# A change to a kernel

A Trainium2 kernel in raw Bass. Each change is traced through the code before it is run; then its result is given, and at the end why.

## The inputs

From the reference program:

~~~python
D_MODEL = 1024
BATCH = 1
SEQ = 512
DEPTH = 2
GRID_W = 64
CTX_LEN = 256
N_MIXERS = 2
N_FNET_LAYERS = (DEPTH + 1) // 2
N_RWKV_LAYERS = DEPTH // 2
N_VRES_LAYERS = N_RWKV_LAYERS - 1
FNET_GROUPS = 4
FNET_GROUP_DIM = D_MODEL // FNET_GROUPS
HEAD_SIZE = 64
N_HEADS = D_MODEL // HEAD_SIZE
D_DECAY_LORA = 64
D_AAA_LORA = 64
D_MV_LORA = 32
D_GATE_LORA = 128
N_DIRS = 2
N_EXPERTS = 16
D_EXPERT = 1024
CAPACITY_FACTOR = 2
NORM_EPS = 1e-6
LNX_EPS = 64e-5
CHUNK = 128
D_MIX = D_MODEL
GMLP_HEADS = 4
GMLP_HEAD_DIM = 64
GMLP_W = GMLP_HEADS * GMLP_HEAD_DIM
SSD_HEADS = 6
SSD_HEAD_DIM = 64
SSD_W = SSD_HEADS * SSD_HEAD_DIM
SSD_GROUPS = 2
SSD_STATE = 64
SSD_CONV = 4
SSD_XBC = SSD_W + 2 * SSD_GROUPS * SSD_STATE
MLA_HEADS = 6
MLA_NOPE = 64
MLA_ROPE = 32
MLA_V = 64
MLA_W = MLA_HEADS * MLA_V
MLA_Q_RANK = 384
MLA_KV_RANK = 256
ROPE_BASE = 10000.0
D_FF = 4 * D_MODEL
EPS = 1e-6
IN_WIDTHS = (2 * GMLP_W, SSD_W, SSD_XBC, SSD_HEADS, MLA_Q_RANK, MLA_KV_RANK, MLA_ROPE)
def setup_inputs(seed=0):
    out = dict(first_inputs(seed))
    for name, value in second_inputs(seed + 1).items():
        if name != "x":
            out[name + "_2"] = value
    return out
def setup_inputs(seed=0):
    import zlib
    import numpy as np
    out = dict(_drawn_inputs(seed))
    spreads = {}
    factors = {'ada_b': 3.055,
     'fnet_bo': 8.0,
     'rw_w1': 3.51,
     'rw_w2': 3.481,
     'rw_lnx_b': 8.0,
     'gmlp_v_norm_g_2': 8.0,
     'gmlp_b_s_2': 8.0,
     'ssd_conv_b_2': 2.832,
     'ssd_norm_g_2': 4.084,
     'mla_q_norm_g_2': 8.0,
     'mla_kv_norm_g_2': 8.0,
     'final_norm_g_2': 2.816}
    for name, (base, spread) in spreads.items():
        noise = np.random.default_rng([zlib.crc32(name.encode()), seed]).standard_normal(out[name].shape)
        drawn = base * np.exp(spread * noise) if base else spread * noise
        out[name] = __import__('jax').numpy.asarray(drawn.astype(out[name].dtype))
    for name, factor in factors.items():
        out[name] = (out[name] * factor).astype(out[name].dtype)
    return out
~~~

## The kernel

This version passes the check below. Parts that the changes do not touch are left out, as marked.

~~~python
import math
from contextlib import ExitStack
import numpy as np
import concourse.bass as bass
from concourse import mybir
F32 = mybir.dt.float32
F32R = mybir.dt.float32r
ALU = mybir.AluOpType
ACT = mybir.ActivationFunctionType
AX = mybir.AxisListType.X
P = 128
D = 1024
KT = D // P
TX, TC = 512, 256
TA = TX + TC
SEGS = ((0, TX), (TX, TC))
XSEG = ((0, TX),)
NE = 16
CAPX, CAPC = 2 * TX // NE, 2 * TC // NE
SLOT = 2048
NSLOT = 8
CH = 64
NCHX, NCHC = TX // CH, TC // CH
# ... lines 24 to 31 left out
def vec_layout():
    off, at = 0, {}
    for name, n in (
        ("norm_g", 32), ("fnet_bo", 8), ("mix", 48), ("w0", 16), ("a0", 16), ("kk", 8), ("ka", 8), ("rk", 8),
        ("lnw", 8), ("lnb", 8), ("final_g", 8), ("nmix", 16), ("nmlp", 16), ("fin2", 8), ("ada_b", 96),
        ("convw", 40), ("convb", 10), ("ssdg", 6), ("qg", 6), ("kvg", 4), ("ssdd", 6), ("c", 16), ("iop", 2), ("selc", 2),
    ):
        at[name] = off
        off += n
    return at, off
# ... lines 42 to 47 stand in the diff
        plan.append((name, src))
        plan.append((name + ".hi", None))
    def cols(name, src, width=256, add=lambda name, src: plan.append((name, src))):
        n = src.shape[1]
        for i, c in enumerate(range(0, n, width)):
            add(f"{name}.{i}", src[:, c:min(n, c + width)])
    def ada(first, last):
        for b in range(first, last):
            plan.append((f"ada.{b}", a["ada_w"][b // ADA_BLOCKS, b % ADA_BLOCKS]))
    def moe(i):
        if i == 0:
            ada(*ADA_TOPK)
        def part(nm, e):
            for r in range(2):
                for n in range(2):
                    plan.append((f"w{nm}{i}.{e}.{r}.{n}",
# ... lines 64 to 69 left out
        if i == 1:
            plan.append(("yh", None))
# ... lines 72 to 75 left out
    for n in range(4):
        plan.append((f"fwo.{n}", a["fnet_wo"][0][:, 256 * n:256 * n + 256]))
        if n == 0:
            plan.append(("router0", a["moe_router"][0]))
        ada(ADA_FO[0] + n, ADA_FO[0] + n + 1)
    ada(*ADA_M0)
    moe(0)
    plan.append(("w1", a["w1cat"]))
# ... lines 84 to 92 stand in the diff
        plan.append((f"hold.{n}", None))
    cols("wo", a["rw_wo"][0])
    plan.insert(len(plan) - 2, ("router1", a["moe_router"][1]))
    moe(1)
    for l in range(2):
        w = a["w_in_2"][l]
        for n in range(2):
            plan.append((f"i{l}.hh.{n}", None))
        cols(f"i{l}.cq", w[:, 1542:1926], add=split)
        split(f"i{l}.ckv", w[:, 1926:2182])
        split(f"i{l}.kr", a["krcat"][l])
        cols(f"i{l}.qb", a["qbcat"][l], 512)
        plan.append((f"i{l}.kvb", a["kvbcat"][l]))
        cols(f"i{l}.xbc", w[:, 896:1536], add=split)
        split(f"i{l}.v", w[:, 256:512])
        split(f"i{l}.u", w[:, 0:256])
        cols(f"i{l}.z", w[:, 512:896], add=split)
        cols(f"i{l}.wout", a["w_out_2"][l], add=split)
        for half in range(2):
            for i in range(8 * half, 8 * half + 8):
                plan.append((f"i{l}.m1.{i}", a["mlp_w1_2"][l, :, 256 * i:256 * i + 256]))
            for n in range(2):
                for r in range(4 * half, 4 * half + 4):
                    plan.append((f"i{l}.m2.{n}.{r}",
# ... lines 117 to 126 left out
def build(nc, a, out, table):
    marks = {}
    ctx = ExitStack()
    with ctx:
        def sb(name, shape):
            return ctx.enter_context(nc.sbuf_tensor(name, shape, F32))
        def semaphore(name):
            return ctx.enter_context(nc.semaphore(name))
        def both(name, shape):
            with nc.sbuf_tensor(name, shape, F32) as plain:
                pass
            return plain, ctx.enter_context(nc.sbuf_tensor(name + "_rounded", shape, F32R))
        X, X_r = both("X", [P, KT, TA])
        H, H_r = both("H", [P, KT, TA])
        ring, ring_r = both("ring", [P, NSLOT, SLOT])
# ... lines 142 to 147 left out
        eps = sb("eps", [P, 4])
        ada = sb("ada", [P, 2, 48, 2])
        csil = sb("csil", [P, KT, 32])
        small = sb("small", [P, 256])
        gsc = small[:, 80:144].rearrange("p (l n k c) -> p l n k c", l=2, n=2, c=2)
        SCRW = 22900
        scr, scr_r = both("scr", [P, SCRW])
        ps = ctx.enter_context(nc.psum_tensor("ps", [P, 8, 512], F32))
        dram = {s: nc.dram_tensor(f"st_{s}", (P, KT, TA), F32).ap() for s in STREAMS}
        values_dram = nc.dram_tensor("st_v", (TA, D), F32).ap()
        def S(off, *dims, of=scr):
            n = int(np.prod(dims))
            assert off + n <= SCRW, (off, dims)
            t = of[:, off:off + n]
            if len(dims) == 2:
                return t.rearrange("p (a b) -> p a b", b=dims[1])
            if len(dims) == 3:
                return t.rearrange("p (a b c) -> p a b c", b=dims[1], c=dims[2])
            if len(dims) == 4:
                return t.rearrange("p (a b c d) -> p a b c d", b=dims[1], c=dims[2], d=dims[3])
            return t
# ... lines 169 to 193 left out
        tensor_done, vector_done, scalar_done, pool_done = (sems[e] for e in "TVAG")
        inputs_in, constants_in, output_out = sems["const"], sems["aux"], sems["out"]
        count = dict.fromkeys(sems, 0)
        waited = {}
        def did(e, ins, name=None, by=1):
            count[e] += by
            if name is not None:
                assert name not in marks, name
                marks[name] = (e, count[e])
        def at(step):
            e, v = table.get(step, ("T", 1)) if not table else table[step]
            return sems[e], v
        def later(eng, step):
            e, v = table.get(step, ("T", 1)) if not table else table[step]
            fresh = waited.get((eng.engine, e), 0) < v
            if fresh:
                waited[eng.engine, e] = v
            return fresh
# ... lines 212 to 227 left out
        def bank(pe, key):
            while nbank[0] % 8 in pinned:
                nbank[0] += 1
            b = nbank[0] % 8
            nbank[0] += 1
            if owner[b] is not None:
                if later(pe, "free." + owner[b]):
                    pe.wait_ge(*at("free." + owner[b]))
            owner[b] = key
            marks["bank." + key] = ("bank", b)
            return ps[:, b, :]
        def tile(eng, key):
            if later(eng, key):
                eng.wait_ge(*at(key))
            return ps[:, table["bank." + key][1] if table else 0, :]
        plan = weight_plan(a)
# ... lines 244 to 247 left out
        place, before, taken = {}, {}, [(-1, None)] * NSLOT
# ... lines 249 to 258 left out
        def slot_free(eng, name):
            if before[name] is not None:
                if later(eng, release(before[name])):
                    eng.wait_ge(*at(release(before[name])))
        def split_high(act, name):
            s, (rows, cols) = place[name]
            n = rows // P * cols
            if later(act, "w." + name):
                act.wait_ge(*at("w." + name))
            slot_free(act, name + ".hi")
            did("A", act.activation(ring_r[:, place[name + ".hi"][0], 0:n], ring[:, s, 0:n], ACT.Copy).then_inc(scalar_done, 1), "wh." + name)
        def split_low(eng, name, e="V", done=vector_done):
            s, (rows, cols) = place[name]
            n = rows // P * cols
            if later(eng, "wh." + name):
                eng.wait_ge(*at("wh." + name))
            did(e, eng.tensor_tensor(ring_r[:, s, 0:n], ring[:, s, 0:n], ring_r[:, place[name + ".hi"][0], 0:n].bitcast(F32),
                                     ALU.subtract).then_inc(done, 1), "ws." + name)
        def split_weight(pe, name):
            if later(pe, "ws." + name):
                pe.wait_ge(*at("ws." + name))
            rows, cols = place[name][1]
            return [ring_r[:, place[w][0], 0:rows // P * cols].rearrange("p (k c) -> p k c", c=cols) for w in (name + ".hi", name)]
        def weight(pe, name, of=ring):
            if later(pe, "w." + name):
                pe.wait_ge(*at("w." + name))
            s, (rows, cols) = place[name]
            n = max(1, rows // P)
            if name in apart:
                return S(apart[name], n, cols)
            return of[0:min(P, rows), s, 0:n * cols].rearrange("p (k c) -> p k c", c=cols)
# ... lines 290 to 352 left out
        V, A_, T_, G_ = "V", "A", "T", "G"
        def col(name, i):
            return vec[:, VEC[name] + i:VEC[name] + i + 1]
        NEXT = {"moe0": "n1", "post": "m1", "moe1": "n20", "wout0": "n30", "mlp0": "n21", "wout1": "n31", "mlp1": "end"}
        EARLY = ["m0"] + list(NEXT.values()) if STOP is None else list(NEXT.values())[:-1]
        def residual_scalar(act, tag, segs, norm, tiles=range(KT)):
            w = sum(s[1] for s in segs)
            if norm in SQUARES:
                for m in tiles:
# ... lines 362 to 367 left out
                    if norm in HIGH:
# ... lines 369 to 372 left out
                        did(A_, act.activation(high_tile(norm, m), H[:, m, 0:TX], ACT.Copy).then_inc(scalar_done, 1), f"{HIGH[norm]}hh{m}")
# ... lines 374 to 379 left out
            for m in tiles if norm in EARLY else ():
                if later(act, f"{tag}.x{m}"):
                    act.wait_ge(*at(f"{tag}.x{m}"))
                did(A_, act.activation(H[:, m, 0:w], X[:, m, 0:w], ACT.Square).then_inc(scalar_done, 1), f"{norm}.sq{m}")
        def norm_sum(dve, norm, k, w):
# ... lines 385 to 395 left out
            did(V, dve.tensor_tensor(H[:, 0, 0:w], H[:, 0, 0:w], H[:, k, 0:w], ALU.add).then_inc(vector_done, 1))
# ... lines 397 to 399 left out
        def squares_scalar(act, tag, segs):
            w = sum(s[1] for s in segs)
            for k in range(KT) if tag not in EARLY else ():
                did(A_, act.activation(H[:, k, 0:w], X[:, k, 0:w], ACT.Square).then_inc(scalar_done, 1), f"{tag}.sq{k}")
# ... lines 404 to 444 left out
        def low_vector(dve, norm, m):
# ... lines 446 to 448 left out
            did(V, dve.tensor_tensor(H_r[:, m, 0:TX], H[:, m, 0:TX], high_tile(norm, m).bitcast(F32), ALU.subtract).then_inc(vector_done, 1), f"{t0}hl{m}")
# ... lines 450 to 460 left out
        def mean_vector(dve, norm, to, tmp=None):
# ... lines 462 to 485 left out
        def norm_tensor(pe, tag, segs):
            if later(pe, f"{tag}.sum"):
                pe.wait_ge(*at(f"{tag}.sum"))
            for s0, sn in segs:
                b = bank(pe, f"{tag}.ss{s0}")
                did(T_, pe.matmul(b[:, 0:sn], ones[:, :], H[:, 0, s0:s0 + sn], start=True, stop=True).then_inc(tensor_done, 1), f"{tag}.ss{s0}")
# ... lines 492 to 520 left out
        def three(pe, out, w, x, start, stop, rest=None):
            pe.matmul(out, w[1], x[0], start=start, stop=False)
            pe.matmul(rest or out, w[0], x[1], start=False, stop=False)
            return pe.matmul(out, w[0], x[0], start=False, stop=stop)
# ... lines 525 to 557 left out
        def ada_bias(act, b):
# ... lines 559 to 562 left out
            for j in range(2):
                did(A_, act.activation(ada[:, layer, m + j, :], t[:, 256 + 2 * j:258 + 2 * j], ACT.Identity,
                                       bias=col("ada_b", 48 * layer + m + j)).then_inc(scalar_done, 1))
# ... lines 566 to 582 left out
        def linear_tensor(pe, tag, wname, rhs, segs, ready, mtiles=8, kt=KT, between=None, behind=None):
            for m in range(mtiles):
                w = weight(pe, f"{wname}.{m // 2}")
                for s0, sn in segs:
                    b = bank(pe, f"{tag}.{m}.{s0}")
                    for k in range(kt):
                        if later(pe, ready(k)):
                            pe.wait_ge(*at(ready(k)))
                        ins = pe.matmul(b[:, 0:sn], w[:, k, (m % 2) * P:(m % 2) * P + P], rhs(k, s0, sn),
                                        start=k == 0, stop=k == kt - 1)
                    did(T_, ins.then_inc(tensor_done, 1), f"{tag}.{m}.{s0}")
                if behind and m:
                    behind(m - 1)
                if m % 2 == 1 or m == mtiles - 1:
                    marks[f"wf.{wname}.{m // 2}"] = (T_, count[T_])
                    if between:
                        between(m // 2)
# ... lines 600 to 642 left out
        def fnet_tensor(pe):
# ... lines 644 to 678 left out
            linear_tensor(pe, "fo", "fwo", lambda k, s0, sn: H[:, k, s0:s0 + sn], SEGS, lambda k: f"fy.{k}",
                          between=lambda n: ada_tensor(pe, ADA_FO[0] + n), behind=lambda k: router_part(pe, 0, k))
        def fnet_scalar(act):
            if later(act, "fz"):
                act.wait_ge(*at("fz"))
            for tt in range(6):
                for gg in range(2):
                    if gg:
                        t = tile(act, f"f1.{tt}.{gg}").rearrange("p (g c) -> p g c", c=256)
                        for lo, hi in ((0, P), (P + 1, 2 * P)):
                            did(A_, act.activation(Z[:, tt, 2:4, lo:hi], t[:, :, lo:hi], ACT.Copy).then_inc(scalar_done, 1))
# ... lines 690 to 693 left out
            for s0, sn in (SEGS[1], SEGS[0]):
# ... lines 695 to 697 left out
                for g in range(4):
                    if g % 2:
                        t = tile(act, f"f2.{g}.{s0}")
                        did(A_, act.activation(H[:, 2 * g + 1, s0 + 1:s0 + sn], t[:, sn - 1:0:-1], ACT.Copy).then_inc(scalar_done, 1))
                        did(A_, act.activation(H[:, 2 * g + 1, s0:s0 + 1], t[:, 0:1], ACT.Copy).then_inc(scalar_done, 1))
                        did(A_, act.activation(H[:, 2 * g, s0:s0 + sn], t[:, 0:sn], ACT.Copy).then_inc(scalar_done, 1), f"free.f2.{g}.{s0}")
                        act.wait_ge(*own(act, A_))
                        did(A_, act.activation(H[0:1, 2 * g + 1, s0:s0 + sn], y[32 * g:32 * g + 1, :], ACT.Copy).then_inc(scalar_done, 1))
# ... lines 706 to 711 left out
        def fnet_vector(dve):
# ... lines 713 to 715 left out
            for tt in range(6):
                t = tile(dve, f"f1.{tt}.0").rearrange("p (g c) -> p g c", c=256)
                for lo, hi in ((0, P), (P + 1, 2 * P)):
                    did(V, dve.tensor_copy(Z[:, tt, 0:2, lo:hi], t[:, :, lo:hi]).then_inc(vector_done, 1))
                did(V, dve.tensor_copy(ZH[:, tt, 0:64].rearrange("p (g c) -> p g c", c=32)[:, :, 0:1], t[:, :, P:P + 1]).then_inc(vector_done, 1),
                    f"free.f1.{tt}.0")
            for s0, sn in (SEGS[1], SEGS[0]):
                for g in (0, 2):
                    t = tile(dve, f"f2.{g}.{s0}")
                    did(V, dve.tensor_copy(H[:, 2 * g + 1, s0 + 1:s0 + sn], t[:, sn - 1:0:-1]).then_inc(vector_done, 1))
                    did(V, dve.tensor_copy(H[:, 2 * g + 1, s0:s0 + 1], t[:, 0:1]).then_inc(vector_done, 1))
                    did(V, dve.tensor_copy(H[:, 2 * g, s0:s0 + sn], t[:, 0:sn]).then_inc(vector_done, 1), f"free.f2.{g}.{s0}")
# ... lines 728 to 730 left out
                    did(V, dve.tensor_copy(H[0:1, 2 * g + 1, s0:s0 + sn], YH[1 if s0 else 0][32 * g:32 * g + 1, :]).then_inc(vector_done, 1))
# ... lines 732 to 793 left out
        def rest_low(dve, m, n):
# ... lines 795 to 798 left out
            did(V, dve.tensor_tensor(YSX_r[:, x0:x1, o], YSX[:, x0:x1, o], RHX[m % 3][:, x0:x1, :].bitcast(F32), ALU.subtract).then_inc(vector_done, 1))
            did(V, dve.tensor_tensor(YSC_r[:, c0:c1, o], YSC[:, c0:c1, o], RHC[m % 3][:, c0:c1, :].bitcast(F32), ALU.subtract).then_inc(vector_done, 1), f"rl.{m}.{n}")
        def gated_low(dve, j):
            if later(dve, f"yh.{j}"):
                dve.wait_ge(*at(f"yh.{j}"))
            did(V, dve.scalar_tensor_tensor(quarters(YSX_r[:, j, :]), quarters(YSX[:, j, :]), GC[:, j:j + 1], YHI(j).bitcast(F32),
                                            ALU.mult, ALU.subtract).then_inc(vector_done, 1), f"yl.{j}")
# ... lines 806 to 898 left out
        def experts_tensor(pe, i, gather, spread):
# ... lines 900 to 939 left out
            def second(e):
                if later(pe, f"hi{i}.{e}"):
                    pe.wait_ge(*at(f"hi{i}.{e}"))
# ... lines 943 to 1154 left out
        def moe_vector(dve, i):
# ... lines 1156 to 1161 left out
            did(V, dve.tensor_tensor(AFF[:, 0:ntt, :], t, MX[:, 0:ntt].unsqueeze(2).to_broadcast([P, ntt, NE]),
                                     ALU.subtract).then_inc(vector_done, 1), f"lg{i}")
# ... lines 1164 to 1220 left out
            def spread(part):
                for n, pre, j in spread_items(i, part):
# ... lines 1223 to 1227 left out
                    did(V, dve.scalar_tensor_tensor(ab, t[:, 0:sn], col("iop", row), ab, ALU.is_equal, ALU.mult,
                                                    accum_out=GC[:, n:n + 1]).then_inc(vector_done, 1))
                    did(V, dve.tensor_scalar(sm[:, j, :], t[:, 0:sn], col("iop", row), None, ALU.is_equal).then_inc(vector_done, 1), f"free.pb{i}.{pre}{j}")
# ... lines 1231 to 1244 left out
        def moe_pool(pool, i):
            for tt in range(6 if i == 0 else 4):
                if later(pool, f"hth{i}.{tt}"):
                    pool.wait_ge(*at(f"hth{i}.{tt}"))
                did(G_, pool.tensor_tensor(HTL[:, tt, :], HT[:, tt, :], HTH[i][tt].bitcast(F32), ALU.subtract).then_inc(pool_done, 1))
            marks[f"htl{i}"] = (G_, count[G_])
            if later(pool, f"xs{i}.3.{KT - 1}"):
                pool.wait_ge(*at(f"xs{i}.3.{KT - 1}"))
            for r in (0, 32):
# ... lines 1254 to 1259 stand in the diff
        KS = [ST[7], S(12288 + 12 * TA, TA)]
        HALF = float(math.exp(-0.5))
        order = (1, 4, 2, 3, 0, 5)
        EXP_AFTER = 2
# ... lines 1264 to 1271 stand in the diff
                for k in range(KT):
                    if later(pe, f"xj{j}.{k}"):
                        pe.wait_ge(*at(f"xj{j}.{k}"))
                    for s0, sn in jsegs(j):
                        ins = pe.matmul(banks[s0][:, 0:sn], w[:, k, :], of[:, k, s0:s0 + sn], start=k == 0, stop=k == KT - 1)
                        if k == KT - 1:
                            did(T_, ins.then_inc(tensor_done, 1), f"{tag}.{s0}")
                    if between:
                        between(k)
# ... lines 1281 to 1286 stand in the diff
                    for s0, sn in SEGS:
                        if later(pe, "free.lw.0"):
                            pe.wait_ge(*at("free.lw.0"))
                        if later(pe, "free.lw.512"):
                            pe.wait_ge(*at("free.lw.512"))
                        b = bank(pe, f"zw{d}.{m}.{s0}")
# ... lines 1293 to 1299 stand in the diff
                    pe.wait_ge(*at(f"ksq.{m}"))
# ... lines 1301 to 1322 stand in the diff
                            pe.wait_ge(*at("free.la.0"))
                        if later(pe, "free.la.512"):
                            pe.wait_ge(*at("free.la.512"))
# ... lines 1326 to 1346 stand in the diff
            down("lg", "g1", 5, None, XX)
            w = weight(pe, "g2")
            for m in range(KT):
# ... lines 1350 to 1353 left out
            marks["wf.g2"] = (T_, count[T_])
        def shifted(eng, e, done, k):
            def sub(out_, a_, b_):
                did(e, eng.tensor_tensor(out_, a_, b_, ALU.subtract).then_inc(done, 1))
# ... lines 1358 to 1361 left out
            h, to = H[:, k, :], XX[:, k, :]
# ... lines 1363 to 1375 left out
            if k < 4:
                sub(to[:, TX + 1:TA], h[:, TX:TA - 1], h[:, TX + 1:TA])
                neg(to[:, TX:TX + 1], h[:, TX:TX + 1])
            else:
                sub(to[:, TX:TA - 1], h[:, TX + 1:TA], h[:, TX:TA - 1])
                neg(to[:, TA - 1:TA], h[:, TA - 1:TA])
            marks[f"xx.{k}"] = (e, count[e])
        XX_POOL = (0, 1, 2, 3)
        def rw_vector(dve):
            def first_mix(k):
                j = order[0]
                if later(dve, f"xx.{k}"):
                    dve.wait_ge(*at(f"xx.{k}"))
                did(V, dve.scalar_tensor_tensor(XJ[:, k, :], XX[:, k, :], col("mix", 8 * j + k), H[:, k, :],
                                                ALU.mult, ALU.add).then_inc(vector_done, 1), f"xj{j}.{k}")
            first_mix(0)
            first_mix(1)
            for k in range(4, KT):
                shifted(dve, V, vector_done, k)
# ... lines 1395 to 1400 stand in the diff
                if n and j != 5:
                    if later(dve, f"xjfree{order[n - 1]}"):
                        dve.wait_ge(*at(f"xjfree{order[n - 1]}"))
                w = TX if j in (0, 5) else TA
# ... lines 1405 to 1421 stand in the diff
                if later(dve, f"ks.{m}"):
                    dve.wait_ge(*at(f"ks.{m}"))
                if m:
# ... lines 1425 to 1436 left out
                for d, AS in ((0, AS0), (1, AS1)):
                    did(V, dve.tensor_scalar(ST[3 + d], AS, col("ka", m), small[:, 32 + m:33 + m], ALU.mult, ALU.add).then_inc(vector_done, 1))
# ... lines 1439 to 1442 left out
                    dve.wait_ge(*at(f"rn.{m}"))
                did(V, dve.scalar_tensor_tensor(ST[0], KS[m % 2], col("kk", m), RN, ALU.mult, ALU.mult).then_inc(vector_done, 1))
                dve.wait_ge(*own(dve, V))
# ... lines 1446 to 1453 stand in the diff
            did(V, dve.memset(EPX[0][:, :, 0:1], 1.0).then_inc(vector_done, 1))
            did(V, dve.memset(EPX[1][:, :, CH:CH + 1], 1.0).then_inc(vector_done, 1))
            if later(dve, "wkvc"):
                dve.wait_ge(*at("wkvc"))
            dve.wait_ge(*own(dve, V))
            first_step = next(units())
            for un in first_step:
                chunk_scan(dve, *un)
                chunk_tildes(dve, *un)
            chunk_begin(dve, *first_step[0])
            if later(dve, "wf.g1"):
                dve.wait_ge(*at("wf.g1"))
            chunk_begin(dve, *first_step[1])
        def stored(stream, m, s, w):
            return dram[stream][:, m, 0:w], ST[s][:, 0:w]
        def rw_scalar(act):
            def store_decay(n):
# ... lines 1471 to 1473 left out
                did(f"sa{n % 4}", act.dma_start(*stored(f"lw{d}", m, n % 4, TA)).then_inc(sems[f"sa{n % 4}"], 16), f"s.lw{d}.{m}", by=16)
            def store_keys(m):
                if later(act, f"kout.{m}"):
                    act.wait_ge(*at(f"kout.{m}"))
                for s, stream in enumerate(("kk", "kka0", "kka1", "kd0", "kd1")):
                    did(f"sa{s}", act.dma_start(*stored(stream, m, s, TA)).then_inc(sems[f"sa{s}"], 16), f"s.{stream}.{m}", by=16)
            def lora(tag, row, func, segs):
                for s0, sn in segs:
# ... lines 1482 to 1487 stand in the diff
                    s = n % 4
                    if n >= 4:
                        if later(act, f"s.lw{(n - 4) // KT}.{(n - 4) % KT}"):
                            act.wait_ge(*at(f"s.lw{(n - 4) // KT}.{(n - 4) % KT}"))
                    for s0, sn in SEGS:
                        t = tile(act, f"zw{d}.{m}.{s0}")
                        did(A_, act.activation(ST[s][:, s0:s0 + sn], t[:, 0:sn], ACT.Sigmoid, bias=col("w0", 8 * d + m)).then_inc(scalar_done, 1), f"free.zw{d}.{m}.{s0}")
# ... lines 1495 to 1501 stand in the diff
                        act.wait_ge(*at(f"kout.{m - 2}"))
                for s0, sn in SEGS:
                    t = tile(act, f"k.{m}.{s0}")
# ... lines 1505 to 1507 left out
                if m:
                    for step in [f"kn.{m - 1}.{s0}" for s0, _ in SEGS]:
                        if later(act, step):
                            act.wait_ge(*at(step))
                did(A_, act.activation(SQ, KS[m % 2], ACT.Square, scale=col("kk", m)).then_inc(scalar_done, 1), f"ksq.{m}")
                if m:
# ... lines 1514 to 1519 stand in the diff
                for s0, sn in SEGS:
# ... lines 1521 to 1526 stand in the diff
            if later(act, f"s.kd0.{KT - 1}"):
                act.wait_ge(*at(f"s.kd0.{KT - 1}"))
            if later(act, f"s.kka1.{KT - 1}"):
# ... lines 1530 to 1535 left out
            first_step = next(units())
            for tag in ("v", "r", "g"):
                if tag == "g":
                    chunk_evict(act, *first_step[0])
                    chunk_evict(act, *first_step[1])
                    lora("lg", 0, ACT.Sigmoid, XSEG)
                for m in range(KT):
# ... lines 1543 to 1547 left out
                        t = tile(act, f"v.{m // 2}.{tt}")
                        did(A_, act.activation(ST[s][:, 256 * (tt % 3):256 * (tt % 3) + 256], t[:, 0:256], ACT.Copy).then_inc(scalar_done, 1), f"free.v.{m // 2}.{tt}")
                    if tag != "v":
                        t = tile(act, f"{tag}.{m}.0")
# ... lines 1552 to 1557 stand in the diff
        def rw_pool(pool):
            for k in XX_POOL:
                shifted(pool, G_, pool_done, k)
            def store(stream, m, s, w, after):
# ... lines 1562 to 1564 left out
            for n in range(1, 2 * KT, 2):
                d, m = divmod(n, KT)
                store(f"lw{d}", m, n % 4, TA, f"lw{d}.{m}")
            def store_values(m):
# ... lines 1569 to 1571 left out
                did(f"st{m % 4}", pool.dma_start(values_dram.rearrange("(t p) f -> p t f", p=P)[:, 3 * h:3 * h + 3, 256 * n:256 * n + 256],
                                                 ST[m % 4][:, 0:TA].rearrange("p (t f) -> p t f", f=256)).then_inc(sems[f"st{m % 4}"], 16), f"s.v.{m}", by=16)
# ... lines 1574 to 1651 left out
        def chunk_streams(d, img):
            lo, hi, every = slice(0, 64), slice(64, 128), slice(0, 128)
# ... lines 1654 to 1799 left out
        def wkv_vector(dve):
# ... lines 1801 to 1813 left out
            def update(un, l):
                u, d, c, img, first = un
                for g in range(2):
                    t = pairs(tile(dve, f"P{u}.{l}.{g}"))
                    x = XI[d][:, 4 * g:4 * g + 4, :]
                    x0 = NM[d][0][:, 4 * g:4 * g + 4, :] if l == 1 else x
                    did(V, dve.tensor_tensor(x, t, x0, ALU.add).then_inc(vector_done, 1), f"xi{u}.{l}.{g}")
                    marks[f"free.P{u}.{l}.{g}"] = (V, count[V])
                if l < LEVELS - 1:
                    dve.wait_ge(*own(dve, V))
                    for g in range(2):
                        did(V, dve.transpose(flat(XT[d][:, 4 * g:4 * g + 4, :]),
                                             flat(XI[d][:, 4 * g:4 * g + 4, :])).then_inc(vector_done, 1), f"xt{u}.{l}.{g}")
# ... lines 1827 to 1874 left out
        def wkv_tensor(pe):
# ... lines 1876 to 1889 left out
            def update(pair, l):
                for u, d, c, img, first in pair:
                    x = NM[d][0] if l == 1 else XI[d]
                    for g in range(2):
                        b = bank(pe, f"P{u}.{l}.{g}")
                        if later(pe, f"free.G{u}.{l}.{g}"):
                            pe.wait_ge(*at(f"free.G{u}.{l}.{g}"))
                        if later(pe, f"xi{u}.{l - 1}.{g}"):
                            pe.wait_ge(*at(f"xi{u}.{l - 1}.{g}"))
                        for j, q, o in each(g):
                            ins = pe.matmul(b[rows(q), o], GT[d][rows(q), j, :], x[rows(q), j, :],
                                            start=True, stop=True)
                        did(T_, ins.then_inc(tensor_done, 1), f"P{u}.{l}.{g}")
# ... lines 1903 to 2037 left out
        def post_vector(dve):
            def bonus(m):
# ... lines 2040 to 2043 left out
                did(V, dve.scalar_tensor_tensor(POK[m][0], POK[m][1], col("rk", m), POK[m][0], ALU.mult, ALU.mult).then_inc(vector_done, 1), f"bs.{m}")
# ... lines 2045 to 2047 left out
            for m in range(KT):
# ... lines 2049 to 2059 left out
                did(V, dve.scalar_tensor_tensor(t, t, col("lnw", m), POB[m % 2], ALU.mult, ALU.add).then_inc(vector_done, 1), f"yb.{m}")
# ... lines 2061 to 2063 left out
                did(V, dve.scalar_tensor_tensor(YA[:, m, :], t, col("lnb", m), POV[m][1], ALU.add, ALU.mult).then_inc(vector_done, 1), f"yo.{m}")
# ... lines 2065 to 2088 left out
        def post_tensor(pe):
            def one(key, matrix, src, after):
# ... lines 2091 to 2093 left out
                did(T_, pe.matmul(b, matrix, src, start=True, stop=True).then_inc(tensor_done, 1), key)
# ... lines 2095 to 2342 left out
        def mla_vector(dve, l):
# ... lines 2344 to 2380 left out
            for k in range(KT) if l == 0 else ():
                did(V, dve.scalar_tensor_tensor(X[:, k, 0:TX], X[:, k, 0:TX], col("final_g", k), RMS1, ALU.mult, ALU.mult).then_inc(vector_done, 1))
# ... lines 2383 to 2434 left out
        def mix_split_low(dve, l, ks):
            for k in ks:
                if later(dve, f"i{l}.mh{k}"):
                    dve.wait_ge(*at(f"i{l}.mh{k}"))
                did(V, dve.tensor_tensor(halves(MIX_r[:, k, :]), halves(MIX[:, k, :]), mix_high(k).bitcast(F32), ALU.subtract).then_inc(vector_done, 1), f"i{l}.ml{k}")
# ... lines 2440 to 2564 left out
        def wout_tensor(pe, l):
            t0 = f"i{l}."
            first, last = (5, 6, 7, 0, 1), (2, 3, 4)
            banks = {}
# ... lines 2569 to 2598 left out
        def mix_scalar(act, l):
# ... lines 2600 to 2608 left out
            for m in range(5):
                if later(act, f"free.{t0}xbc{m}"):
                    act.wait_ge(*at(f"free.{t0}xbc{m}"))
                did(A_, act.activation(XBC[:, m, :], TB[:, m % 2, :], ACT.Identity, scale=col("convw", 20 * l + 15 + m),
                                       bias=col("convb", 5 * l + m)).then_inc(scalar_done, 1), f"{t0}cl{m}")
# ... lines 2614 to 2665 left out
            if later(act, f"{t0}mix"):
                act.wait_ge(*at(f"{t0}mix"))
            mix_split_high(act, l, (2, 3, 4))
            split_high(act, f"{t0}wout.3")
        def mix_vector(dve, l):
# ... lines 2671 to 2725 left out
            a2 = AC2[:, 0, :].rearrange("p (c h) -> p c h", h=6)
            did(V, dve.tensor_tensor(DEC[:, 0, :].rearrange("p (c h) -> p c h", h=6), ends, a2, ALU.subtract).then_inc(vector_done, 1))
            did(V, dve.tensor_copy(DEC[:, 1, :].rearrange("p (c h) -> p c h", h=6), ends).then_inc(vector_done, 1), f"{t0}dc")
            for h in range(6):
                for c in range(4):
                    did(V, dve.tensor_scalar(WW[:, h, c * P:c * P + P], ABS[:, h, c * P:c * P + P],
                                             AC2[:, 0, 6 * c + h:6 * c + h + 1], 0.0, ALU.subtract, ALU.min).then_inc(vector_done, 1))
# ... lines 2733 to 2792 left out
            for m in range(3):
# ... lines 2794 to 2804 left out
                did(V, dve.scalar_tensor_tensor(y, XBC[:, m, :], col("ssdd", 3 * l + m), y, ALU.mult, ALU.add).then_inc(vector_done, 1))
# ... lines 2806 to 2852 left out
        def high_weights(act, l, j):
# ... lines 2854 to 2857 left out
            if j >= 2:
                if later(act, "wf." + slots[j - 2][4]):
                    act.wait_ge(*at("wf." + slots[j - 2][4]))
            did(A_, act.activation(WHI[j % 2], ring[:, place[name][0], :], ACT.Copy).then_inc(scalar_done, 1), f"wh.{name}")
        def low_weights(dve, l, j):
# ... lines 2863 to 2866 left out
            did(V, dve.tensor_tensor(ring_r[:, at_slot, :], ring[:, at_slot, :], WHI[j % 2].bitcast(F32), ALU.subtract).then_inc(vector_done, 1), f"ws.{name}")
        def mlp_tensor(pe, l):
            t0 = f"i{l}."
            for j, (half, kind, i, n, name) in enumerate(mlp_slots(l)):
# ... lines 2871 to 2889 left out
                else:
                    if i == 0:
                        banks = [bank(pe, f"{t0}m2{half}.{4 * n + m}.0") for m in range(4)]
# ... lines 2893 to 2908 left out
        def mlp_scalar(act, l):
# ... lines 2910 to 2913 left out
            for j, (half, kind, i, n, name) in enumerate(slots):
                if kind == 1:
# ... lines 2916 to 2921 left out
                    for f in (16 * half + 2 * i, 16 * half + 2 * i + 1):
                        if later(act, f"{t0}rl{f}"):
                            act.wait_ge(*at(f"{t0}rl{f}"))
                        if half and f == 16:
                            if later(act, f"wf.{slots[15][4]}"):
                                act.wait_ge(*at(f"wf.{slots[15][4]}"))
# ... lines 2928 to 2932 left out
        def mlp_vector(dve, l):
# ... lines 2934 to 2938 left out
            for j, (half, kind, i, n, name) in enumerate(slots):
                if kind == 1:
# ... lines 2941 to 2944 left out
                    for f in (16 * half + 2 * i, 16 * half + 2 * i + 1):
                        if later(dve, f"{t0}hbh{f}"):
                            dve.wait_ge(*at(f"{t0}hbh{f}"))
                        did(V, dve.tensor_tensor(low_tile(f % 16), halves(RL[:, f % 2, :]),
                                                 halves(HBH[:, f % 16, :].bitcast(F32)), ALU.subtract).then_inc(vector_done, 1), f"{t0}hb{f}")
# ... lines 2950 to 2965 left out
        def _(sp):
# ... lines 2967 to 2976 left out
            for name, src in plan:
# ... lines 2978 to 2988 left out
                rows, cols = place[name][1]
# ... lines 2990 to 3009 left out
            for k in range(0, KT, 2):
                if later(sp, f"end.h{k + 1}"):
                    sp.wait_ge(*at(f"end.h{k + 1}"))
                did("out", sp.dma_start(out.rearrange("(k p) t -> p k t", p=P)[:, k:k + 2], H[:, k:k + 2, 0:TX]).then_inc(output_out, 16), by=16)
# ... lines 3014 to 3061 left out
        def _(dve):
# ... lines 3063 to 3070 left out
            for st in stages():
# ... lines 3072 to 3075 left out
                elif st == "end":
                    if STOP is None:
                        norm_vector(dve, st, XSEG, vgain("fin2", 0), False)
                    else:
# ... lines 3080 to 3084 left out
                        did(V, dve.tensor_copy(H[:, :, 0:TX], X[:, :, 0:TX]).then_inc(vector_done, 1))
# ... lines 3086 to 3178 left out
def constants():
# ... lines 3180 to 3184 left out
    cs, sn = dft(256)
    c["dftC"] = np.concatenate([cs[:, 0:129], sn[:, 1:128]], 1)
    c["dftTc"] = np.concatenate([cs, -sn], 1)
    cs, sn = dft(TX)
# ... lines 3189 to 3200 left out
    for d in range(2):
        strict, incl = (s < t, s <= t) if d == 0 else (s > t, s >= t)
        md.append(np.tile(np.concatenate([strict, incl], 1), (2, 1)))
        for l in range(LEVELS):
            lo, hi = (s >> l, t >> l) if d == 0 else (t >> l, s >> l)
            lm.append(np.tile((lo % 2 == 0) & (hi == lo + 1), (2, 1)))
# ... lines 3207 to 3279 left out
~~~

## The check

Each version is built for the chip and then run in the instruction-level simulator with its race detector on. The run must end, and the outputs must be finite and agree with the reference within bounds. A version can fail by a data race, a semaphore race, a deadlock, NaN or inf, wrong values, a read of memory that it has not written, or a refusal by the build. The simulator fills memory that was never written with NaN and refuses most reads of bytes that still belong to an earlier tile.

## Change 1, to the kernel above

~~~diff
--- before.py
+++ after.py
@@ -42,6 +42,7 @@
 VEC, NVEC = vec_layout()
 LASTS = {f"i{l}.hh.{n}": f"i{l}.z.1" for l in range(2) for n in range(2)}
 LASTS["yh"] = "i0.ckv"
+LASTS.update({"xh.0": "wr.3.hi", "xh.1": "wr.3.hi", "xh.2": "wv.3.hi", "a2": "wk.3.hi"})
 def weight_plan(a):
     plan = []
     def split(name, src):
@@ -84,9 +85,10 @@
     plan.append(("w2", a["w2cat"]))
     plan.append(("a1", a["a1cat"]))
     plan.append(("a2", a["a2cat"]))
-    cols("wk", a["rw_wk"][0])
-    cols("wv", a["rw_wv"][0])
-    cols("wr", a["rw_wr"][0])
+    for n in range(3):
+        plan.append((f"xh.{n}", None))
+    for nm in ("wk", "wv", "wr"):
+        cols(nm, a[f"rw_{nm}"][0], add=split)
     plan.append(("g1", a["rw_g1"][0]))
     plan.append(("g2", a["rw_g2"][0]))
     for n in range(7):
@@ -1254,6 +1256,28 @@
                 did("aux", pool.dma_start(sel[r:r + NE, :, :], a["sel"].rearrange("e (j p) -> e j p", p=P)).then_inc(constants_in, 16), f"sel{i}" if r else None, by=16)
         XX = S(0, KT, TA)
         XJ = S(6144, KT, TA)
+        XJ_r = S(6144, KT, TA, of=scr_r)
+        def mix_parts(k, s0, sn):
+            if s0 >= TX:
+                o = TC * k + s0 - TX
+                return ring_r[:, place["xh.2"][0], o:o + sn], XJ_r[:, k, s0:s0 + sn]
+            o = TX * (k % 4) + s0
+            return ring_r[:, place[f"xh.{k // 4}"][0], o:o + sn], XJ_r[:, k, s0:s0 + sn]
+        def mixed_high(act, j, k):
+            if later(act, f"xj{j}.{k}"):
+                act.wait_ge(*at(f"xj{j}.{k}"))
+            for n in range(3) if (j, k) == (2, 0) else ():
+                slot_free(act, f"xh.{n}")
+            for s0, sn in jsegs(j):
+                did(A_, act.activation(mix_parts(k, s0, sn)[0], XJ[:, k, s0:s0 + sn], ACT.Copy).then_inc(scalar_done, 1))
+            marks[f"xjh{j}.{k}"] = (A_, count[A_])
+        def mixed_low(dve, j, k):
+            if later(dve, f"xjh{j}.{k}"):
+                dve.wait_ge(*at(f"xjh{j}.{k}"))
+            for s0, sn in jsegs(j):
+                hi, lo = mix_parts(k, s0, sn)
+                did(V, dve.tensor_tensor(lo, lo.bitcast(F32), hi.bitcast(F32), ALU.subtract).then_inc(vector_done, 1))
+            marks[f"xjl{j}.{k}"] = (V, count[V])
         ST = [S(12288 + TA * n, TA) for n in range(10)]
         LH = S(12288 + 10 * TA, 2, TA)
         SQ, RN, AS0, AS1 = ST[5], ST[6], ST[8], ST[9]
@@ -1264,8 +1288,6 @@
         def jsegs(j):
             return XSEG if j in (0, 5) else SEGS
         def rw_tensor(pe):
-            def xj(j):
-                return lambda k, s0, sn: XJ[:, k, s0:s0 + sn]
             def down(tag, wn, j, last_name, of=XJ, between=None):
                 w = weight(pe, wn)
                 banks = {s0: bank(pe, f"{tag}.{s0}") for s0, sn in jsegs(j)}
@@ -1281,6 +1303,7 @@
                 marks["wf." + wn] = (T_, count[T_])
                 marks[f"xjfree{j}"] = (T_, count[T_])
             down("lw", "w1", 1, None)
+            down("la", "a1", 4, None)
             w = weight(pe, "w2")
             for d in range(2):
                 for m in range(KT):
@@ -1293,7 +1316,6 @@
                         did(T_, pe.matmul(b[:, 0:sn], w[64 * d:64 * d + 64, 0, m * P:m * P + P],
                                           LH[64 * d:64 * d + 64, 0, s0:s0 + sn], start=True, stop=True).then_inc(tensor_done, 1), f"zw{d}.{m}.{s0}")
             marks["wf.w2"] = (T_, count[T_])
-            down("la", "a1", 4, None)
             wa = weight(pe, "a2")
             def head_norm(m):
                 if later(pe, f"ksq.{m}"):
@@ -1301,22 +1323,7 @@
                 for s0, sn in SEGS:
                     b = bank(pe, f"kn.{m}.{s0}")
                     did(T_, pe.matmul(b[:, 0:sn], bones[:, :], SQ[:, s0:s0 + sn], start=True, stop=True).then_inc(tensor_done, 1), f"kn.{m}.{s0}")
-            for m in range(KT):
-                w = weight(pe, f"wk.{m // 2}")
-                for s0, sn in SEGS:
-                    if s0 and m:
-                        head_norm(m - 1)
-                    b = bank(pe, f"k.{m}.{s0}")
-                    for k in range(KT):
-                        if later(pe, f"xj2.{k}"):
-                            pe.wait_ge(*at(f"xj2.{k}"))
-                        ins = pe.matmul(b[:, 0:sn], w[:, k, (m % 2) * P:(m % 2) * P + P], XJ[:, k, s0:s0 + sn],
-                                        start=k == 0, stop=k == KT - 1)
-                    did(T_, ins.then_inc(tensor_done, 1), f"k.{m}.{s0}")
-                if m % 2:
-                    marks[f"wf.wk.{m // 2}"] = (T_, count[T_])
-                if m == KT - 1:
-                    marks["xjfree2"] = (T_, count[T_])
+            def lora_a(m):
                 for d in range(2):
                     for s0, sn in SEGS:
                         if later(pe, "free.la.0"):
@@ -1326,21 +1333,52 @@
                         b = bank(pe, f"a{d}.{m}.{s0}")
                         did(T_, pe.matmul(b[:, 0:sn], wa[64 * d:64 * d + 64, 0, m * P:m * P + P],
                                           LH[64 * d:64 * d + 64, 1, s0:s0 + sn], start=True, stop=True).then_inc(tensor_done, 1), f"a{d}.{m}.{s0}")
+            def products(items, j):
+                banks = [bank(pe, key)[:, 0:sn] for key, sn, ops in items]
+                for k in range(KT):
+                    if later(pe, f"xjl{j}.{k}"):
+                        pe.wait_ge(*at(f"xjl{j}.{k}"))
+                    for b, (key, sn, ops) in zip(banks, items):
+                        ins = three(pe, b, *ops(k), k == 0, k == KT - 1)
+                        if k == KT - 1:
+                            did(T_, ins.then_inc(tensor_done, 1), key)
+            def column(tag, wname, m, s0, sn):
+                w = split_weight(pe, f"{wname}.{m // 2}")
+                o = (m % 2) * P
+                return f"{tag}.{m}.{s0}", sn, lambda k: ([x[:, k, o:o + P] for x in w], mix_parts(k, s0, sn))
+            products([column("k", "wk", m, s0, sn) for m in range(2) for s0, sn in SEGS], 2)
+            marks["wf.wk.0"] = (T_, count[T_])
+            lora_a(0)
+            head_norm(0)
+            lora_a(1)
+            for m in range(2, KT):
+                products([column("k", "wk", m, 0, TX)], 2)
+                head_norm(m - 1)
+                products([column("k", "wk", m, TX, TC)], 2)
+                if m % 2:
+                    marks[f"wf.wk.{m // 2}"] = (T_, count[T_])
+                if m == KT - 1:
+                    marks["xjfree2"] = (T_, count[T_])
+                lora_a(m)
             head_norm(KT - 1)
             marks["wf.a2"] = (T_, count[T_])
+            def token_rows(n, tt):
+                w = split_weight(pe, f"wv.{n}")
+                return f"v.{n}.{tt}", 256, lambda k: (mix_parts(k, tt * P, P), [x[:, k, :] for x in w])
             for n in range(4):
-                w = weight(pe, f"wv.{n}")
-                for tt in range(TA // P):
-                    b = bank(pe, f"v.{n}.{tt}")
-                    for k in range(KT):
-                        if later(pe, f"xj3.{k}"):
-                            pe.wait_ge(*at(f"xj3.{k}"))
-                        ins = pe.matmul(b[:, 0:256], XJ[:, k, tt * P:tt * P + P], w[:, k, :], start=k == 0, stop=k == KT - 1)
-                    did(T_, ins.then_inc(tensor_done, 1), f"v.{n}.{tt}")
+                if n == 0:
+                    products([token_rows(0, tt) for tt in range(TA // P)], 3)
+                for tt in range(TA // P) if n else ():
+                    products([token_rows(n, tt)], 3)
                 marks[f"wf.wv.{n}"] = (T_, count[T_])
-            marks["xjfree3"] = (T_, count[T_])
-            linear_tensor(pe, "r", "wr", xj(0), jsegs(0), lambda k: f"xj0.{k}")
-            marks["xjfree0"] = (T_, count[T_])
+            marks["xjfree3"] = marks["wf.xh.2"] = (T_, count[T_])
+            products([column("r", "wr", m, 0, TX) for m in range(2)], 0)
+            marks["wf.wr.0"] = (T_, count[T_])
+            for m in range(2, KT):
+                products([column("r", "wr", m, 0, TX)], 0)
+                if m % 2:
+                    marks[f"wf.wr.{m // 2}"] = (T_, count[T_])
+            marks["xjfree0"] = marks["wf.xh.0"] = marks["wf.xh.1"] = (T_, count[T_])
             first_step = next(units())
             chunk_products(pe, *first_step[0])
             chunk_products(pe, *first_step[1])
@@ -1395,6 +1433,16 @@
                 first_mix(k - 2)
             first_mix(KT - 2)
             first_mix(KT - 1)
+            def mix_k(n, k):
+                j = order[n]
+                if later(dve, f"xjfree{order[n - 1]}"):
+                    dve.wait_ge(*at(f"xjfree{order[n - 1]}"))
+                did(V, dve.scalar_tensor_tensor(XJ[:, k, :], XX[:, k, :], col("mix", 8 * j + k), H[:, k, :],
+                                                ALU.mult, ALU.add).then_inc(vector_done, 1), f"xj{j}.{k}")
+                if k:
+                    mixed_low(dve, j, k - 1)
+                if k == KT - 1:
+                    mixed_low(dve, j, k)
             def mix(n):
                 j = order[n]
                 to = XX if j == 5 else XJ
@@ -1405,17 +1453,26 @@
                 for k in range(KT):
                     did(V, dve.scalar_tensor_tensor(to[:, k, 0:w], XX[:, k, 0:w], col("mix", 8 * j + k), H[:, k, 0:w],
                                                     ALU.mult, ALU.add).then_inc(vector_done, 1), f"xj{j}.{k}")
+                    if j in (2, 3, 0) and k:
+                        mixed_low(dve, j, k - 1)
+                if j in (2, 3, 0):
+                    mixed_low(dve, j, KT - 1)
+            mix(1)
             for d in range(2):
                 for m in range(KT):
                     s = (d * KT + m) % 4
                     if later(dve, f"zs{d}.{m}"):
                         dve.wait_ge(*at(f"zs{d}.{m}"))
                     did(V, dve.tensor_scalar(ST[s], ST[s], -HALF, None, ALU.mult).then_inc(vector_done, 1), f"lw{d}.{m}")
-                    if d == 0 and m == 0:
-                        mix(1)
-            mix(2)
+                    if d == 0:
+                        mix_k(2, m)
+                    if d == 1 and m in (3, 6):
+                        split_low(dve, f"wk.{m // 4}")
             for m in range(KT):
+                if m in (3, 5):
+                    split_low(dve, f"wk.{m // 2 + 1}")
                 if m == KT - 1:
+                    split_low(dve, "wv.0")
                     mix(3)
                 if later(dve, f"as.{m}"):
                     dve.wait_ge(*at(f"as.{m}"))
@@ -1446,8 +1503,14 @@
                 for d, AS in ((0, AS0), (1, AS1)):
                     did(V, dve.tensor_tensor(ST[1 + d], ST[0], AS, ALU.mult).then_inc(vector_done, 1))
                 marks[f"kout.{m}"] = (V, count[V])
+            for n in range(1, 4):
+                split_low(dve, f"wv.{n}")
+            split_low(dve, "wr.0")
             mix(4)
+            split_low(dve, "wr.1")
             mix(5)
+            split_low(dve, "wr.2")
+            split_low(dve, "wr.3")
             for step in (f"s.kd1.{KT - 1}", f"s.kd0.{KT - 1}"):
                 if later(dve, step):
                     dve.wait_ge(*at(step))
@@ -1482,6 +1545,7 @@
                     t = tile(act, f"{tag}.{s0}")
                     did(A_, act.activation(LH[:, row, s0:s0 + sn], t[:, 0:sn], func).then_inc(scalar_done, 1), f"free.{tag}.{s0}")
             lora("lw", 0, ACT.Tanh, SEGS)
+            lora("la", 1, ACT.Copy, SEGS)
             for d in range(2):
                 for m in range(KT):
                     n = d * KT + m
@@ -1495,7 +1559,10 @@
                     marks[f"zs{d}.{m}"] = (A_, count[A_])
                     if n % 2:
                         store_decay(n - 1)
-            lora("la", 1, ACT.Copy, SEGS)
+                    if 1 <= n <= KT:
+                        mixed_high(act, 2, n - 1)
+                    if d == 1 and m in (2, 5):
+                        split_high(act, f"wk.{m // 4}")
             for m in range(KT):
                 if m >= 2:
                     if later(act, f"kout.{m - 2}"):
@@ -1514,6 +1581,8 @@
                     store_keys(m - 1)
                 for d, AS in ((0, AS0), (1, AS1)):
                     for s0, sn in SEGS:
+                        for k in range(4 * d + 2 * (s0 > 0), 4 * d + 2 * (s0 > 0) + 2) if m == KT - 1 else ():
+                            mixed_high(act, 3, k)
                         t = tile(act, f"a{d}.{m}.{s0}")
                         did(A_, act.activation(AS[:, s0:s0 + sn], t[:, 0:sn], ACT.Sigmoid, bias=col("a0", 8 * d + m)).then_inc(scalar_done, 1), f"free.a{d}.{m}.{s0}")
                 marks[f"as.{m}"] = (A_, count[A_])
@@ -1521,6 +1590,10 @@
                     t = tile(act, f"kn.{m}.{s0}")
                     did(A_, act.activation(RN[:, s0:s0 + sn], t[:, 0:sn], ACT.Abs_reciprocal_sqrt, bias=eps[:, 2:3]).then_inc(scalar_done, 1), f"free.kn.{m}.{s0}")
                 marks[f"rn.{m}"] = (A_, count[A_])
+                if m in (2, 4):
+                    split_high(act, f"wk.{m // 2 + 1}")
+                if m == 6:
+                    split_high(act, "wv.0")
             store_keys(KT - 1)
             if later(act, f"s.kd1.{KT - 1}"):
                 act.wait_ge(*at(f"s.kd1.{KT - 1}"))
@@ -1552,6 +1625,10 @@
                         did(A_, act.activation(ST[s][:, 0:TX], t, ACT.Copy).then_inc(scalar_done, 1), f"free.{tag}.{m}.0")
                     marks[f"{tag}o.{m}"] = (A_, count[A_])
                     n += 1
+                    if tag != "g" and m % 2 == 0 and (tag, m) != ("r", KT - 2):
+                        split_high(act, f"w{tag}.{m // 2 + 1}" if m < KT - 2 else "wr.0")
+                    for k in range(KT) if (tag, m) == ("v", KT - 1) else ():
+                        mixed_high(act, 0, k)
                     if tag == "r" and m == EXP_AFTER:
                         chunk_exps(act, *first_step[0])
                         chunk_exps(act, *first_step[1])
~~~

### Trace

1. The hunks, in order.
   - `LASTS` gains `xh.0`, `xh.1` (to `wr.3.hi`), `xh.2` (to `wv.3.hi`) and `a2` (to `wk.3.hi`).
   - The plan gains `xh.0..2` and `.hi` partners for the `wk`, `wv`, `wr` quarters.
   - `XJ_r`, `mix_parts`, `mixed_high` (ScalarE) and `mixed_low` (VectorE) split mixes 2, 3, 0.
   - TensorE: `la` moves ahead of the `zw` loop; k, v, r become three-product sums.
   - VectorE: `mix(1)` moves up; `mix_k(2, m)` and the `split_low` calls are interleaved.
   - ScalarE: `la` moves up; the `mixed_high` and `split_high` calls are interleaved.

2. Sizes. `SLOT` is 2048. `xh.0` holds four tiles of 512, offsets 0, 512, 1024, 1536, ending at 2048; `xh.1` holds k = 4..7 likewise; `xh.2` holds eight of 256, ending at 2048. Token row tt = 5 at k = 7 gives 1792 + 640 - 512 = 1920, plus 128 = 2048. A weight quarter is 8 * 256 = 2048. All fit.

3. Operands. `three(pe, b, *ops(k), ...)` takes [high, low] on each side. `column` gives a 128-column stationary operand and up to 512 moving columns; `token_rows` gives 128 stationary and 256 moving. Each sum has its own bank, so `start` on one does not clear another's bits; the Trainium skill's page on PSUM puts that clearing at bank and quadrant. High and low parts are written through the rounded aliases. Legal.

4. Are mix parts overwritten while read? `mixed_high(3, k)` waits `xj3.k`, which VectorE issues after `xjfree2`, the end of TensorE's k products. Mix 0 waits `xjfree3` likewise. `mixed_low` waits `xjh`, and TensorE waits `xjl`, which covers the high part by the chain. No unordered access appears.

5. The start of the phase. TensorE runs `lw`, `la`, then `zw`. `la` needs `xj4`, from `mix(1)`, which needs only `xjfree1`. ScalarE at n = 1 does `zs0.1`, then high 0; VectorE at m = 1 waits `zs0.1`, mixes k = 1, then waits `xjh2.0`. At m = 7 VectorE waits `xjh2.7`, issued at n = 8 after `zs1.0`; that activation needs the store of `lw0.4`, already issued. The chain moves.

6. Slots for wk. The allocator is left out. On oldest-last-use reuse, `wk.0` is the eighth name after w1, w2, a1, a2 and the three xh, so `wk.0.hi`, `wk.1`, `wk.1.hi` follow w1, w2, a1. ScalarE splits `wk.1` at d = 1, m = 5, needing `wf.w2`, hence `zw` up to m = 7. By then ScalarE has freed banks through m = 5, and two sums per m leave room for m = 6 and 7. No cycle.

7. The key loop. Banks from 0, counted relatively: k.0 and k.1 take 0..3, a for m = 0 takes 4..7, kn.0 takes 0, 1, a for m = 1 takes 2..5. Banks 2, 3 need k.1 evicted, early in ScalarE's m = 1 and before it waits for a.1. At m = 2, k.2.0 takes 6, kn.1 takes 7 and 0, k.2.512 takes 1. `wk.2` is split high at m = 2 and low at VectorE's m = 3; TensorE wants it at m = 4. `wk.3`: 4, 5, then 6. At m = 7 `mix(3)` waits `xjfree2`; ScalarE then alternates highs 0,1 / 2,3 / 4,5 / 6,7 with the a tiles, which TensorE issues without waiting for mix 3. This closes.

8. The v splits. ScalarE issues `wv.1`, `wv.2`, `wv.3`, `wr.0` at v m = 0, 2, 4, 6. VectorE's `split_low` calls stand in that order after the key loop. Each `wv.n` is needed by TensorE only after column n - 1, whose first rows release the ScalarE split. `mix(4)` then waits `xjfree3`, and ScalarE takes the eight highs of mix 0 after v m = 7. This advances.

9. The r splits. The line `if tag != "g" and m % 2 == 0 and (tag, m) != ("r", KT - 2):` gives `wr.1` at r m = 0, `wr.2` at m = 2, `wr.3` at m = 4. VectorE has `split_low(dve, "wr.1")`, `mix(5)`, `wr.2`, `wr.3`, and only after these the store waits, the `EPX` memsets, `chunk_scan` and `chunk_tildes` for `first_step`.

10. Does something ScalarE does before r m = 4 need that later VectorE work? Yes, as the printed order suggests: `if tag == "r" and m == EXP_AFTER:` with `EXP_AFTER = 2` runs `chunk_exps` for both units at r m = 2, straight after `split_high(act, "wr.2")`. VectorE meanwhile reaches `split_low(dve, "wr.3")`, whose first act is to wait for `wh.wr.3`, issued by ScalarE two trips later.

11. Does `chunk_exps` wait for `chunk_scan`? Its body is left out. The evidence: VectorE sets `EPX[0][:, :, 0:1]` and `EPX[1][:, :, CH:CH + 1]` to 1.0, the exponential of an empty prefix sum at the two directions' ends; the other columns would be exponentials of the scanned log decays. VectorE does scan, then tildes, per unit, with the exponentials on ScalarE between. If so, ScalarE at r m = 2 waits for a scan that VectorE issues after `wr.3`, and VectorE waits for `wh.wr.3`, which ScalarE issues at r m = 4.

12. Can anything break that ring? ScalarE's queue is in order (the Trainium skill's TensorE page calls it strict FIFO), as is VectorE's. The scan is not issued elsewhere for `first_step`: `for un in first_step:` is the printed place. Before the change VectorE went from `mix(5)` to the scan with no wait on r's evictions, so `EXP_AFTER = 2` was harmless. A multiplicative scan of already exponentiated decays would avoid the ring, and the hidden body leaves that open.

13. Weighing. Sizes, operands, mix-part ordering, banks and the earlier splits close. The remaining fault is a cycle between ScalarE at r m = 2 and VectorE at `wr.3`, independent of timing if the exponentials consume the scan. The forecast is a deadlock, with the unprinted body of `chunk_exps` as the doubt.

Verdict before the run: it deadlocks (chance of passing: 22 in 100).

### Result

The version read memory that it had not written, or went out of bounds.

~~~text
RuntimeError: Attempt to read data for sbuf tensor scr_rounded (id: 23) accessed memory that's potentially conflicting with
  - scr (line 138, 
~~~

## Trying a fix

The message reports a read through `scr_rounded` of bytes that conflict with `scr`; the rest is cut. Line 138 belongs to `scr`: it is the failing version's `with nc.sbuf_tensor(name, shape, F32) as plain:`. Both names cover one address range. `mix_k` and `mix` write `XJ`, cut from `scr`. `mixed_low` then takes `lo`, cut from `scr_r` by `mix_parts`, and reads `lo.bitcast(F32)`. A bitcast changes the dtype, not the tensor, so the first low part reads unrounded bytes under the wrong name. The added `tensor_tensor` line in `mixed_low` is the fault. The repair must read the mix as `XJ` and keep the write through `lo`, as `split_low` and `low_vector` do. Writing the mixes through `XJ_r` instead would round away the low part. The high operand is written and read through `ring_r`; no other printed place has the slip.

~~~diff
--- before.py
+++ after.py
@@ -1277,5 +1277,5 @@
             for s0, sn in jsegs(j):
                 hi, lo = mix_parts(k, s0, sn)
-                did(V, dve.tensor_tensor(lo, lo.bitcast(F32), hi.bitcast(F32), ALU.subtract).then_inc(vector_done, 1))
+                did(V, dve.tensor_tensor(lo, XJ[:, k, s0:s0 + sn], hi.bitcast(F32), ALU.subtract).then_inc(vector_done, 1))
             marks[f"xjl{j}.{k}"] = (V, count[V])
         ST = [S(12288 + TA * n, TA) for n in range(10)]
~~~

The subtraction now reads each mix under the name that wrote it and leaves the rounded low part for TensorE, over exactly the same elements, so the reported conflict closes. No count or wait moves. The fault stopped the run early, so the cycle of steps 10 and 11 remains untested: if `chunk_exps` consumes the scan, ScalarE at r m = 2 and VectorE at `wr.3` would still deadlock. That doubt weighs heavily. Chance of passing: 42 in 100.

The patched version was refused by the build.

~~~text
DOES NOT COMPILE: (TensorTensor: I-22766)Source Kernel "kernel:"File "kernel.py",line 1279 [INTERNAL_ERROR] [NCC_IBIR228] State buffer allocation failed: total size of tensors that need to be allocated in state buffer to execute I-22766 exceeds state buffer per-partition capacity.
Total accessed bytes per partition: 248744
Tensor details:
scr: 91600 Bytes per Partition and total of: 11724800 Bytes in SB
ring_rounded: 65536 Bytes per Partition and total of: 8388608 Bytes in SB
scr_rounded: 91600 Bytes per Partition and total of: 11724800 Bytes in SB
SB partition size: 229376
[cut]
~~~

### A second try, on top of the first

The run shows that the first cause held and that its patch fell short. The read conflict is gone, but the build refuses the patched subtraction, at line 1279 of its file. That one instruction names `scr` (91600 bytes per partition), `ring_rounded` (65536) and `scr_rounded` (91600): 248736, against 229376, though the two `scr` names share bytes. The message is cut after its figures. This `tensor_tensor` may name two of these tensors, not all three. The subtraction can write plain `XJ`, and after a wait on VectorE's own count `tensor_copy` rounds it into `lo`: 157136, then 183200. `mixed_high` and `split_low` name only two. Steps 10 and 11 also leave a likely cycle: `wh.wr.3` has to come before `chunk_exps`, so its split moves to r m = 2.

~~~diff
--- before.py
+++ after.py
@@ -1276,6 +1276,10 @@
                 dve.wait_ge(*at(f"xjh{j}.{k}"))
             for s0, sn in jsegs(j):
-                hi, lo = mix_parts(k, s0, sn)
-                did(V, dve.tensor_tensor(lo, XJ[:, k, s0:s0 + sn], hi.bitcast(F32), ALU.subtract).then_inc(vector_done, 1))
+                hi = mix_parts(k, s0, sn)[0]
+                x = XJ[:, k, s0:s0 + sn]
+                did(V, dve.tensor_tensor(x, x, hi.bitcast(F32), ALU.subtract).then_inc(vector_done, 1))
+            dve.wait_ge(*own(dve, V))
+            for s0, sn in jsegs(j):
+                did(V, dve.tensor_copy(mix_parts(k, s0, sn)[1], XJ[:, k, s0:s0 + sn]).then_inc(vector_done, 1))
             marks[f"xjl{j}.{k}"] = (V, count[V])
         ST = [S(12288 + TA * n, TA) for n in range(10)]
@@ -1626,9 +1630,10 @@
                     marks[f"{tag}o.{m}"] = (A_, count[A_])
                     n += 1
-                    if tag != "g" and m % 2 == 0 and (tag, m) != ("r", KT - 2):
+                    if tag != "g" and m % 2 == 0 and (tag, m) not in (("r", 4), ("r", KT - 2)):
                         split_high(act, f"w{tag}.{m // 2 + 1}" if m < KT - 2 else "wr.0")
                     for k in range(KT) if (tag, m) == ("v", KT - 1) else ():
                         mixed_high(act, 0, k)
                     if tag == "r" and m == EXP_AFTER:
+                        split_high(act, "wr.3")
                         chunk_exps(act, *first_step[0])
                         chunk_exps(act, *first_step[1])
~~~

Each new instruction fits the partition, and the wait orders the copy after the difference. The copy rounds the same difference, and `xjl` marks its end. The high part of `wr.3` at r m = 2 likely reuses a slot from `wr.0`, whose last products come before r.2, so no new cycle is expected. Left-out slot rules, more VectorE work and a hidden race remain as risks, yet passing is somewhat more likely than not. Chance of passing: 64 in 100.

The patched version passed the check.

The pass confirms that the split of the difference and the rounding copy meet both the ownership rule and the build's capacity rule. It was not run on a chip. The build's refusal of the first patch had not shown that the read conflict was gone, since a version is run in the simulator only after it is built; this pass is what shows it. The patch ends both refusals and changes no value. It gives up the single-instruction low part: each mix tile pays one more VectorE pass per segment, with a wait between. The sum 248736 is of the three listed tensors; the message's total is "248744", 8 bytes more. Moving `split_high(act, "wr.3")` rests on the left-out bodies of `chunk_exps` and the allocator, and was not run alone, so neither the cycle nor that move is proven.

## Why change 1 failed

Two rules decide the case. The first comes from the check: most reads are refused when their bytes still belong to another tensor, and `both` makes two tensors over the same bytes. Before the change no printed line gave `XJ` a rounded view: the printed lines write and read it as `scr` alone.

The second comes from the build's refusal: it adds up the whole of each tensor that the refused instruction names, and counts two names over the same bytes twice. The failing version's subtraction named only `scr_rounded` and `ring_rounded`, so it stayed within the limit. Correcting the read alone brought in `scr` as a third name.

Only the checker objects to the first read. By the code, both names give the same address and the bitcast gives the same dtype, and the write is ordered before the read. For that read the patch quiets the check; it mends nothing that a chip would meet. Subtracting in place under the plain name and then copying into the rounded one satisfies both rules and gives the same low part.

The trace in hindsight. Step 3 went wrong. It says "High and low parts are written through the rounded aliases. Legal." It checked the output names and assumed the inputs were fine; no step quoted the body of `mixed_low`. Step 4 tested only ordering. Step 13 then repeated the error by counting the operands among the things that close.

Printed lines showed the rule kept elsewhere: `rest_low` reads `YSX` while writing `YSX_r`, and bitcasts only the high part in `RHX`, whose definition and writes are left out. The kernel with that line passed the build, so the tensors that the line names fit together. Copying that pattern for the mixes, as the first try did, does not fit, because the high part lies in the ring. Adding up the tensors that the instruction names would have shown this.

Steps 10 to 13 forecast a deadlock at `wr.3`. The first run stopped at the read and the second at the build, so neither shows it. The patched version issues the high part of `wr.3` before `chunk_exps`, and it passed. A version with the subtraction mended and the old order of `wr.3` was not run, so the suspicion is neither confirmed nor refuted.

To carry over. When a change uses a buffer through two tensors laid over the same bytes, check for each input which tensor name last wrote those bytes. A bitcast of the other name does not change whose tensor is read. Then add up the full sizes of all tensors that one instruction names, since overlapping names are counted separately.
